# A change to a kernel

A Trainium2 kernel in raw Bass for eight cores. Each change is traced through the code before it is run; then its result is given, and at the end why.

## The inputs

From the reference program:

~~~python
D_MODEL = 2048
BATCH = 1
SEQ = 256
DEPTH = 1
DEC_BATCH = 8
DEC_SEQ = 4
PAST_LEN = 2048
PAGE_SIZE = 128
HEAD_DIM = 128
MLSTM_HEADS = 8
GDN_HEADS = 8
MLSTM_WIDTH = MLSTM_HEADS * HEAD_DIM
GDN_WIDTH = GDN_HEADS * HEAD_DIM
MIX_WIDTH = MLSTM_WIDTH + GDN_WIDTH
CONV_W = 4
N_META = 16
CHUNK = 64
D_FF = -(-8 * D_MODEL // (3 * 256)) * 256
EPS = 1e-6
IN_SIZES = (MLSTM_WIDTH,) * 4 + (MLSTM_HEADS,) * 2 + (GDN_WIDTH,) * 4 + (GDN_HEADS,) * 2
IN_COLS = sum(IN_SIZES)
kernel_name = "hymba_mlstm_gdn_decode_step"
_drawn_inputs = setup_inputs
def setup_inputs(seed: int = 0) -> dict:
    key = jax.random.key(seed)
    ks = jax.random.split(key, 32)
    f32 = jnp.float32
    nrm = lambda k, shape, s: jax.random.normal(k, shape, f32) * s
    gain = lambda k, shape: 1.0 + 0.05 * jax.random.normal(k, shape, f32)
    dt = jnp.exp(jax.random.uniform(ks[20], (DEPTH, GDN_HEADS), f32, np.log(1e-3), np.log(1e-1)))
    return {
        "x_prompt": nrm(ks[0], (BATCH, SEQ, D_MODEL), 1.0),
        "x_sample": nrm(ks[1], (DEC_BATCH, DEC_SEQ, D_MODEL), 1.0),
        "state_mlstm_C": nrm(ks[2], (DEPTH, DEC_BATCH, MLSTM_HEADS, HEAD_DIM, HEAD_DIM), 0.1),
        "state_mlstm_n": nrm(ks[3], (DEPTH, DEC_BATCH, MLSTM_HEADS, HEAD_DIM), 0.5),
        "state_mlstm_m": 2.0 + nrm(ks[4], (DEPTH, DEC_BATCH, MLSTM_HEADS), 1.0),
        "state_gdn_S": nrm(ks[5], (DEPTH, DEC_BATCH, GDN_HEADS, HEAD_DIM, HEAD_DIM), 0.05),
        "state_gdn_conv": nrm(ks[6], (DEPTH, DEC_BATCH, CONV_W - 1, 3 * GDN_WIDTH), 0.5),
        "meta_tokens": nrm(ks[7], (N_META, D_MODEL), 1.0),
        "norm_pre_mix": gain(ks[8], (DEPTH, D_MODEL)),
        "norm_post_mix": gain(ks[9], (DEPTH, D_MODEL)),
        "norm_pre_ffn": gain(ks[10], (DEPTH, D_MODEL)),
        "norm_post_ffn": gain(ks[11], (DEPTH, D_MODEL)),
        "w_in": nrm(ks[12], (DEPTH, D_MODEL, IN_COLS), D_MODEL ** -0.5),
        "mlstm_b_i": nrm(ks[13], (DEPTH, MLSTM_HEADS), 0.1),
        "mlstm_b_f": 3.0 + nrm(ks[14], (DEPTH, MLSTM_HEADS), 0.5),
        "mlstm_norm": gain(ks[15], (DEPTH, MLSTM_HEADS, HEAD_DIM)),
        "gdn_conv_w": nrm(ks[16], (DEPTH, CONV_W, 3 * GDN_WIDTH), CONV_W ** -0.5),
        "gdn_A_log": jnp.log(jax.random.uniform(ks[17], (DEPTH, GDN_HEADS), f32, 1.0, 16.0)),
        "gdn_dt_bias": jnp.log(jnp.expm1(dt)),
        "gdn_norm": gain(ks[18], (DEPTH, GDN_HEADS, HEAD_DIM)),
        "w_out": nrm(ks[19], (DEPTH, MIX_WIDTH, D_MODEL), MIX_WIDTH ** -0.5),
        "w_gate_up": nrm(ks[21], (DEPTH, D_MODEL, 2 * D_FF), D_MODEL ** -0.5),
        "w_down": nrm(ks[22], (DEPTH, D_FF, D_MODEL), D_FF ** -0.5),
    }
def setup_inputs(seed=0):
    import zlib
    import numpy as np
    out = dict(_drawn_inputs(seed))
    spreads = {}
    factors = {}
    for name, (base, spread) in spreads.items():
        noise = np.random.default_rng([zlib.crc32(name.encode()), seed]).standard_normal(out[name].shape)
        drawn = base * np.exp(spread * noise) if base else spread * noise
        out[name] = __import__('jax').numpy.asarray(drawn.astype(out[name].dtype))
    for name, factor in factors.items():
        out[name] = (out[name] * factor).astype(out[name].dtype)
    return out
~~~

## The kernel

This version passes the check below. Parts that the changes do not touch are left out, as marked.

~~~python
from contextlib import ExitStack
import numpy as np
import concourse.bass as bass
from concourse import mybir
F32 = mybir.dt.float32
F32R = mybir.dt.float32r
U8 = mybir.dt.uint8
ALU = mybir.AluOpType
ACT = mybir.ActivationFunctionType
CORES = 8
P = 128
D = 2048
KT = D // P
H = 8
# ... lines 15 to 18 left out
OWN = OWN_P + DEC
# ... lines 20 to 27 left out
LO = 64
# ... lines 29 to 55 left out
    return sum(n for _, _, n in extents(lv))
# ... lines 57 to 103 left out
class Steps:
    def __init__(self, sem, names):
        self.sem, self.names, self.done = sem, names.split(), 0
    def at(self, it, name):
        return it * len(self.names) + self.names.index(name) + 1
    def step(self, name):
        assert self.names[self.done % len(self.names)] == name, (name, self.names[self.done % len(self.names)])
        self.done += 1
        return self.sem, 1
def need(eng, *steps):
    for c, it, name in steps:
        if it >= 0:
            eng.wait_ge(c.sem, c.at(it, name))
U_OUT = 8 * H
U_FF = U_OUT + KT
# ... lines 119 to 122 left out
_at = FF_ORDER.index
# ... lines 124 to 128 left out
UNITS = U_FF + len(FF_ORDER)
OUT_ORDER = [x for h in range(H) for x in (h, H + h)]
T0, T3, GK, GV, MK, MV = 0, 3, 4, 5, 6, 7
DONE = [2, 4, 6, 8, 16, 24, 32, 40]
# ... lines 133 to 140 stand in the diff
    for u in range(UNITS):
        if u == U_OUT + early:
            turn = list(range(early, early + late)) + turn
            last += [U_OUT - 1] * late
# ... lines 145 to 153 left out
MIX_AT = U_FF + RAW_SLOTS + LATE_RAW
STATES_AT = (MIX_AT + 1, MIX_AT + 2)
RAW_PLACES = RAW_SLOTS + LATE_RAW + 1 + len(STATES_AT)
RAW_AT, RAW_BEFORE = places(RAW_SLOTS, LATE_RAW, (MIX_AT,) + STATES_AT)
RAW_USE = [RAW_AT[:u + 1].count(RAW_AT[u]) for u in range(UNITS)]
HI_AHEAD = HI_SLOTS
SPLIT = [u for u in range(UNITS) if is_split(u)]
HI_COUNT = {u: n + 1 for n, u in enumerate(SPLIT)}
# ... lines 162 to 167 stand in the diff
FIRST_ROUND = ["cols"] + ROUND
LAST_ROUND = [x + (x + 1) // 2 if isinstance(x, int) else x for x in ROUND]
ROUNDS = [FIRST_ROUND] + [ROUND] * (H - 2) + [LAST_ROUND]
def parts_before(order):
# ... lines 172 to 180 left out
def build_layer(nc, A, O):
    with ExitStack() as ctx:
        def sb(name, shape, dt=F32, c=ctx):
            return c.enter_context(nc.sbuf_tensor(name, shape, dt))
        def sem(name):
            return ctx.enter_context(nc.semaphore(name))
        raw_w = ExitStack()
        raw = [sb(f"raw{i}", [P, 2048], F32, raw_w) for i in range(RAW_SLOTS)]
# ... lines 189 to 198 left out
        x_own = sb("x_own", [P, KT, OWN], F32, late_w)
        late_w.close()
        ctx.enter_context(nc.sbuf_tensor("u_room", [P, max(KT * TU, (LATE_RAW - 1) * 2048 + KT * OWN)], F32))
        early = ExitStack()
        u_own = sb("u_own", [P, KT, LO + HQ], F32R, early)
        head_sel = sb("head_sel", [H, H, P], F32, early)
        early.close()
        raw.append(sb(f"raw{len(raw)}", [P, 2048], F32, early))
        early.close()
        wlo.append(sb(f"wlo{len(wlo)}", [P, 2048], F32R, early))
        early.close()
        ctx.enter_context(nc.sbuf_tensor("early_room", [P, KT * (LO + HQ) + H * P], F32))
        wg = ExitStack()
# ... lines 212 to 217 stand in the diff
        eps_c = sb("eps_c", [P, 2])
        convw = sb("convw", [P, TAPS * 3 * H])
        conv_in = sb("conv_in", [P, 3, H, HALO])
        conv_out = sb("conv_out", [P, 3, H, 2 * HALO])
# ... lines 222 to 237 left out
        def C(name, rows=P):
            a, b = CONST_AT[name]
            return cst[0:rows, a:b]
        ident, ones, mean = C("ident"), C("ones"), C("mean")
# ... lines 242 to 248 left out
        sq = m_("sq", [P, T + OWN])
# ... lines 250 to 263 left out
        osq, g_mix, gates_zo, g_gate = l_("osq", [P, OWN]), l_("g_mix", [P, OWN]), l_("gates_zo", [P, 2, OWN]), l_("g_gate", [P, OWN])
# ... lines 265 to 267 left out
        hm, hsq, m_mix = l_("hm", [P, P]), l_("hsq", [P, P]), l_("m_mix", [P, OWN])
# ... lines 269 to 279 left out
        x_t = sb("x_t", [P, KT, TU], F32, x_ctx)
        x_ctx.close()
        f_ctx = ExitStack()
        f_ = lambda name, shape, dt=F32: sb(name, shape, dt, f_ctx)
        y_rows = f_("y_rows", [LO + OWN, D])
        u2 = f_("u2", [P, KT, LO + OWN], F32R)
# ... lines 286 to 292 stand in the diff
        extra_w.close()
        wlo.append(sb(f"wlo{len(wlo)}", [P, 2048], F32R, f_ctx))
        f_ctx.close()
        raw += raw_states
# ... lines 297 to 304 left out
        psum = ctx.enter_context(nc.psum_tensor("psum", [P, 8, 512], F32))
        raw_in = [sem(f"raw_in{i}") for i in range(RAW_PLACES)]
        last_in = [sem(f"last_in{i}") for i in range(LAST_PARTS)]
        hi_done, lo_done, unit_done = sem("hi_done"), sem("lo_done"), sem("unit_done")
        x_in = [sem(f"x_in{i}") for i in range(4)]
        norms_in, const_in, small_in, joins_in, gates_in, states_in, x_own_in = (sem(n) for n in (
            "norms_in", "const_in", "small_in", "joins_in", "gates_in", "states_in", "x_own_in"))
        stored, states_out, y_stored, ffn_pads = sem("stored"), sem("states_out"), sem("y_stored"), sem("ffn_pads")
        a_pool = Steps(sem("a_pool"), "eps upad sq0 sq1 once zst zcs pads")
        a_act = Steps(sem("a_act"), "sq2 sq3 uo ln r rc0 rc1 ea abs exp ln1 bexp iexp em eg end wl kh")
        a_dve = Steps(sem("a_dve"), "xn0 xn1 xn2 xn3 ulo gates z0 z1 z2 z3 li0 li1 yf0 yf1 yf2 an lf lb sp lfv lgv bsc gsc c t8 mx ng msc rown it wlp wls ngg kh0 kh1 kh2 kh3"
                      + " gb gown egi nb bc mo joins cols")
        a_pe = Steps(sem("a_pe"), "gates ss rc sel cols")
        ev = Steps(sem("ev"), "t tqq tqs tqz tqm")
        kv = Steps(sem("kv"), "gk gv mk mv")
        n_pe = Steps(sem("n_pe"), "tq")
        n_pool = Steps(sem("n_pool"), "padq pad save saveq samp sampq")
        n_conv = Steps(sem("n_conv"), " ".join(f"c{c}{i}" for c in "qkv" for i in range(TAPS)))
        n_dve = Steps(sem("n_dve"), "kp ks qp qs vp vs")
        n_act = Steps(sem("n_act"), "k1 k2 k3 esq v1 v2 v3")
        lvs = range(1, LEVELS)
        g_pe = Steps(sem("g_pe"), names_in(ROUND, False))
        g_act = Steps(sem("g_act"), "ln rs decx deco z1 z2 z3 vb0 vb1 vb2 osq oln ors mixhi")
        g_dve = Steps(sem("g_dve"), "bct e0 e1 e2 eo kn qn qeg nat qkd u0 t0 p1 t1 u1 kh0 kh1 p2 t2 u2 kh2 kh3 p3 t3 u3 p4 t4 u4 gate p5 t5 u5 p6 u6"
                      " w0 s1 x1 w1 s2 x2 w2 ss sp omul omix mixlo")
        g_pool = Steps(sem("g_pool"), "ui")
# ... lines 331 to 344 stand in the diff
            return lo_done, LO_COUNT[u]
        def parts_of(u):
            w = LAST_W if u == UNITS - 1 else 2048
            return [(a, a + w) for a in range(0, 2048, w)]
        def arrival(u, n):
            return (last_in[n], 16) if u == UNITS - 1 else (raw_in[RAW_AT[u]], 16 * RAW_USE[u])
        def split_hi(act, u):
            if HI_BEFORE[u] >= 0:
                act.wait_ge(unit_done, HI_BEFORE[u] + 1)
            for n, (a, b) in enumerate(parts_of(u)):
                act.wait_ge(*arrival(u, n))
                act.activation(whi[HI_AT[u]][:, a:b], raw[RAW_AT[u]][:, a:b], ACT.Copy).then_inc(hi_done, 1)
        def split_lo(eng, u):
            for n, (a, b) in enumerate(parts_of(u)):
                eng.wait_ge(hi_done, HI_COUNT[u] + n)
                eng.tensor_tensor(wlo[RAW_AT[u]][:, a:b], raw[RAW_AT[u]][:, a:b], whi[HI_AT[u]][:, a:b].bitcast(F32),
                                  ALU.subtract).then_inc(lo_done, 1)
        def split_half(dve, u, half):
            dve.wait_ge(hi_done, HI_COUNT[u])
            at = slice(1024 * half, 1024 * half + 1024)
            ins = dve.tensor_tensor(wlo[RAW_AT[u]][:, at], raw[RAW_AT[u]][:, at], whi[HI_AT[u]][:, at].bitcast(F32), ALU.subtract)
            if half:
                ins.then_inc(lo_done, 1)
# ... lines 368 to 380 left out
        by8 = lambda t: t[:, :, :].rearrange("p (b k) t -> p b k t", b=2)
        banks8 = lambda b: psum[:, b:b + 2, 0:8 * OWN].rearrange("p b (k t) -> p b k t", k=8)
        weights8 = lambda n: norms[:, n * KT:n * KT + KT].rearrange("p (b k) -> p b k", b=2).unsqueeze(3).to_broadcast([P, 2, 8, OWN])
        each_tile = lambda t: t[:, :].unsqueeze(1).to_broadcast([P, KT, OWN])
# ... lines 385 to 388 left out
        def _(sp):
            for q in range(4):
                sp.dma_start(x_t[:, 4 * q:4 * q + 4, :], A["x_t"][:, 4 * q:4 * q + 4, :]).then_inc(x_in[q], 16)
            sp.dma_start(wg_raw[:, :, :], A["w_gates"]).then_inc(gates_in, 16)
            for u in range(UNITS):
                if u == 5:
                    sp.dma_start(states[:, :, :], A["states"]).then_inc(states_in, 16)
                if u == MIX_AT:
                    sp.wait_ge(ffn_pads, 1)
                if u in STATES_AT:
                    sp.wait_ge(states_out, 16 * 2 * H)
                if RAW_BEFORE[u] >= 0:
                    sp.wait_ge(unit_done, RAW_BEFORE[u] + 1)
                if u < U_OUT:
                    src = A["w_in"][u]
                elif u < U_FF:
                    src = A["w_out"][OUT_ORDER[u - U_OUT]]
                else:
                    kind, g, i = FF_ORDER[u - U_FF]
                    src = A["w_gate_up"][8 * g + i] if kind == "gu" else A["w_down"][4 * g + i]
                for n, (a, b) in enumerate(parts_of(u)):
                    sp.dma_start(raw[RAW_AT[u]][:, a:b], src[:, a:b]).then_inc(arrival(u, n)[0], 16)
                if u == 1:
                    for dst, name in ((convw, "convw"), (conv_in, "conv_in"), (head_sel, "head_sel"), (row_c, "scan"),
                                      (valid, "valid"), (bias8, "bias8"), (mp, "m_in")):
                        src = A[name]
                        sp.dma_start(dst[tuple(slice(None) for _ in src.shape)], src).then_inc(small_in, 16)
                if RAW_BEFORE[u] == U_OUT - 1 > RAW_BEFORE[u - 1]:
# ... lines 417 to 426 stand in the diff
            pool.memset(r_own[:, :], 0.0)
            pool.memset(eps_c[:, 1:2], 1.0).then_inc(*a_pool.step("eps"))
            pool.memset(u_own[:, :, HQ:LO].bitcast(F32), 0.0).then_inc(*a_pool.step("upad"))
            for q in (0, 1):
                need(pool, (a_dve, 0, f"xn{q}"))
                pool.tensor_tensor(four(x_t, q), four(x_t, q), four(x_t, q), ALU.mult).then_inc(*a_pool.step(f"sq{q}"))
            need(pool, (a_pe, 0, "ss"))
            pool.memset(mix[:, :, OWN:LO].bitcast(F32), 0.0).then_inc(*a_pool.step("once"))
# ... lines 435 to 439 left out
            def cached_rows(h):
                need(pool, (n_conv, h - 1, "cv3"))
                pool.wait_ge(small_in, 16 * SMALL)
                pool.tensor_copy(stage_q[:, HALO + OWN_P:2 * HALO + OWN_P], conv_in[:, 0, h, :]).then_inc(*n_pool.step("padq"))
                pool.tensor_copy(stage[:, :, SAMPLE_AT - HALO:SAMPLE_AT], conv_in[:, 1:3, h, :]).then_inc(*n_pool.step("pad"))
            def last_rows(h):
                need(pool, (kv, h, "gv"))
                pool.tensor_copy(conv_out[:, 1:3, h, 0:HALO], stage[:, :, NP:NP + HALO]).then_inc(*n_pool.step("save"))
                pool.tensor_copy(conv_out[:, 0, h, 0:HALO], stage_q[:, OWN_P:OWN_P + HALO]).then_inc(*n_pool.step("saveq"))
                pool.tensor_copy(conv_out[:, 1:3, h, HALO:], stage[:, :, STAGE_W - HALO:STAGE_W]).then_inc(*n_pool.step("samp"))
                pool.tensor_copy(conv_out[:, 0, h, HALO:], stage_q[:, HQ:HQ + HALO]).then_inc(*n_pool.step("sampq"))
            def identities(h):
                need(pool, (g_pe, h - 1, "w2"))
                pool.tensor_tensor(uinv[:, 0:T], C("ident3"), C("ident3"), ALU.mult).then_inc(*g_pool.step("ui"))
            def store_states(h):
                need(pool, (g_dve, h, "sp"), (m_dve, h, "cn"))
                pool.dma_start(O["states"][:, h, :], states[:, h, :]).then_inc(states_out, 16)
                pool.dma_start(O["p_states"][:, h, :], p_states[:, h, :]).then_inc(states_out, 16)
# ... lines 458 to 464 left out
            pool.dma_start(O["m"], m_out[:, :]).then_inc(stored, 16)
# ... lines 466 to 476 left out
            pool.memset(h_st[:, :, :, OWN:LO].bitcast(F32), 0.0).then_inc(ffn_pads, 1)
            need(pool, (n_pool, H - 1, "sampq"))
            pool.dma_start(O["conv"], conv_out[:, :, :, :]).then_inc(stored, 16)
        @block.scalar
        def _(act):
            act.add_instruction(mybir.InstLoadActFuncSet(name=nc.get_next_instruction_name(), act_func_set_id=EXP_LN_SET,
                                                         engine=mybir.EngineType.Activation))
            act.dma_start(norms[:, :], A["norms"]).then_inc(norms_in, 16)
            act.dma_start(cst[:, :], A["table"]).then_inc(const_in, 16)
            def runner(own, it):
                def s(name, out, in_, fn, *needs, dep=True, **kw):
                    need(act, *needs)
                    if dep and own.done:
                        act.wait_ge(own.sem, own.done)
                    act.activation(out, in_, fn, **kw).then_inc(*own.step(name))
# ... lines 492 to 504 left out
            def own_rows(h):
                act.wait_ge(unit_done, 8 * h + T3 + 1)
# ... lines 507 to 541 left out
            split_hi(act, 9)
            swish(0, "k")
            squares_kq(0)
            split_hi(act, 10)
            swish(0, "v")
            split_hi(act, 11)
            def filling(h):
                hi = lambda g, i: (lambda: split_hi(act, 8 * g + i))
                todo = []
                if h + 1 < H:
                    todo += [(6, hi(h + 2, 0)), (9, hi(h + 2, 1)), (21, hi(h + 2, 2)), (27, hi(h + 2, 3)), (DONE[T3], lambda: own_rows(h + 1)),
# ... lines 553 to 559 stand in the diff
                        todo.pop(0)[1]()
                return go
            for h in range(H):
                go = filling(h)
# ... lines 564 to 566 left out
                g("ln", sq[:, :], b4[:, 0:T + OWN], ACT.Ln, (g_pe, h, "ss"), bias=eps)
                g("rs", sq[:, :], sq[:, :], ACT.Exp, scale=-0.5)
                g("decx", dec[:, :], dec[:, :], ACT.Exp, (g_dve, h, "e2"), dep=False)
                g("deco", dec_own[:, :], dec_own[:, :], ACT.Exp, (g_dve, h, "eo"), dep=False)
# ... lines 571 to 583 left out
                m("v2", v_tok[0:OWN, 2, 0:P], b7[0:OWN, 2 * P:3 * P], ACT.Copy, dep=False)
                go(PARTS_BEFORE["m_num"])
                m("absd", den[0:OWN, :], b7[0:OWN, P:CN], ACT.Abs, (m_pe, h, "num"), (m_dve, h - 1, "mix"))
                go(PARTS_BEFORE["x1"])
                m("hsq", hsq[0:OWN, :], hm[0:OWN, :], ACT.Square, (m_dve, h, "h"), dep=False, accum_out=h_sum[0:OWN, :])
                m("ln", h_sum[0:OWN, :], h_sum[0:OWN, :], ACT.Ln, scale=1.0 / P, bias=eps_c[0:OWN, 0:1])
                m("rs", h_sum[0:OWN, :], h_sum[0:OWN, :], ACT.Exp, scale=-0.5)
                go(PARTS_BEFORE["o"])
                g("osq", osq[:, :], b4[:, P + OWN:P + 2 * OWN], ACT.Square, (g_pe, h, "o"), (g_dve, h - 1, "omul"), dep=False)
                go(PARTS_BEFORE["ms"])
# ... lines 594 to 601 stand in the diff
            def squares_of_rows(s, rows_at, at, pe_steps):
# ... lines 603 to 626 stand in the diff
                if kind == "gu" and j == 7:
                    act.wait_ge(unit_done, u + 1)
                    s("g", gu_rows[:, 0, :], psum[0:LO + OWN, 0, :], ACT.Copy, (f_pe, g - 1, "sel"), (o_act, 0, "r2"), dep=False,
                      scale=r_ffn[0:LO + OWN, :])
                if u + HI_AHEAD < UNITS:
                    split_hi(act, u + HI_AHEAD)
                if i in HIDDEN_AT:
# ... lines 634 to 636 left out
                    s("e", fe[:, :, :], gt, ACT.Exp, (f_pe, gg, "sel"), (f_dve, gg - 1, "a"), scale=-1.0)
                    s("l", fe[:, :, :], fe[:, :, :], ACT.Ln, bias=one)
                    s("s", fe[:, :, :], fe[:, :, :], ACT.Exp, scale=-1.0)
                    if gg >= 2:
                        act.wait_ge(unit_done, down_done(gg - 2))
# ... lines 642 to 647 left out
        def _(pe):
            def mm(out, a, b, start=True, stop=True):
                return pe.matmul(out, a, b, start=start, stop=stop, skip_group_check=True)
            def all_tokens(out, w, k, start, stop):
                return pe.matmul(out, w, u_all[:, k, :], start=start, stop=stop)
            def own_tokens(bank, x, n, unit, at, start, stop):
                mm(psum[0:LO + n, bank, :], x[:, 0:LO + n], w_hi(unit, at, at + 512), start, False)
                return mm(psum[0:n, bank, :], x[:, 0:n], w_lo(unit, at, at + 512), False, stop)
            pe.wait_ge(const_in, 16)
            def squares(q):
# ... lines 658 to 669 left out
            squares(3).then_inc(*a_pe.step("ss"))
            def unit_part(h, part):
                i = next(i for i in range(8) if part < DONE[i])
                n, at = 8 * h + i, part - (DONE[i - 1] if i else 0)
                if i <= T3:
                    if at == 0:
                        pe.wait_ge(*lo_of(n))
# ... lines 677 to 681 left out
                    if at == 1:
                        ins.then_inc(unit_done, 1)
                    return
                bank = 0 if i in (GK, MK) else 1
                if at == 0:
                    pe.wait_ge(*arrival(n, 0))
                    need(pe, *{GK: [(kv, h - 1, "mk")], GV: [(kv, h - 1, "mv")], MK: [(kv, h, "gk")], MV: [(kv, h, "gv")]}[i])
                for k in (2 * at, 2 * at + 1):
                    ins = all_tokens(psum[:, bank, 0:TU], raw[RAW_AT[n]][:, k * P:k * P + P], k, k == 0, k == KT - 1)
                if at == 7:
                    ins.then_inc(unit_done, 1)
            def transpose_own(h):
                need(pe, (ev, h, "t"))
                for q in range(4):
                    ins = mm(psum[:, 2, q * HQ:q * HQ + HQ], q_rows[:, q * P:q * P + P], C("sel", LO + HQ))
                ins.then_inc(*n_pe.step("tq"))
# ... lines 698 to 709 stand in the diff
            for at in (0, LO):
                ins = mm(psum[at:at + HQ, 3, TU:TU + 1], r_all[0:1, TU - HQ:TU], ones[0:1, 0:1])
            ins.then_inc(*a_pe.step("rc"))
            need(pe, (a_dve, 0, "gates"), (a_act, 0, "rc1"))
            for q in range(4):
                ins = mm(psum[0:H, 3 + q, 0:TU], ident[0:4 * H, q * H:q * H + H], gates[:, :])
            ins.then_inc(*a_pe.step("sel"))
# ... lines 717 to 727 left out
            def round_steps(h):
# ... lines 729 to 733 left out
                def ss():
                    need(pe, (n_act, h, "esq"), (g_dve, h - 1, "omul"), (a_dve, 0, "cols"))
                    mm(b4[:, 0:T + OWN], ones, sq[:, :]).then_inc(*g_pe.step("ss"))
                def bc():
                    need(pe, (g_dve, h - 1, "w2"), (a_dve, 0, "egi"), (a_act, 0, "kh"))
                    pe.wait_ge(small_in, 16 * SMALL)
                    mm(b5[:, 0:B_W], head_sel[:, h, :], rows_b[:, :]).then_inc(*g_pe.step("bc"))
                def kk():
# ... lines 742 to 744 left out
                    mm(b4[0:OWN, T:T + OWN], kn[:, tokens(2)], qn[:, :]).then_inc(*g_pe.step("kk"))
# ... lines 746 to 783 left out
                def w0():
                    need(pe, (g_act, h, "vb2"), (g_dve, h, f"u{LEVELS - 1}"))
                    mm(b5[:, 0:P], uinv[:, 0:P], vb_tok[:, 0, :]).then_inc(*g_pe.step("w0"))
                def s1():
                    need(pe, (g_dve, h, "w0"))
                    mm(b6[:, 0:P], kh_tok[:, 0, :], wv[:, 0, :]).then_inc(*g_pe.step("s1"))
                def x1():
                    need(pe, (g_dve, h, "s1"))
                    mm(b4[:, 0:P], kn[:, P:2 * P], chunk[:, 0, :]).then_inc(*g_pe.step("x1"))
                def w1():
                    need(pe, (g_dve, h, "x1"))
                    mm(b5[:, P:2 * P], uinv[:, P:2 * P], vb_tok[:, 1, :]).then_inc(*g_pe.step("w1"))
                def s2():
                    need(pe, (g_dve, h, "w1"))
                    mm(b6[:, P:2 * P], kh_tok[:, 1, :], wv[:, 1, :]).then_inc(*g_pe.step("s2"))
                def x2():
# ... lines 800 to 802 left out
                    mm(b4[OWN_P:OWN, 0:P], kn[:, OWN0 + OWN_P:T], S_in).then_inc(*g_pe.step("x2"))
                def w2():
                    need(pe, (g_dve, h, "x2"))
                    mm(b5[0:OWN, 2 * P:3 * P], uinv[0:OWN, 2 * P:T], vb_tok[0:OWN, 2, :]).then_inc(*g_pe.step("w2"))
                def o():
                    need(pe, (g_dve, h, "w2"))
                    a = P + OWN
                    mm(b4[:, a:a + OWN], wv[0:OWN, 2, :], dec_own[0:OWN, :], True, False)
                    mm(b4[:, a:a + OWN_P], chunk[:, 1, :], qeg[:, 0:OWN_P], False, False)
                    mm(b4[:, a + OWN_P:a + OWN], S_in, qeg[:, OWN_P:OWN], False, True).then_inc(*g_pe.step("o"))
                def st():
                    mm(b6[:, 2 * P:3 * P], kh_tok[0:OWN, 2, :], wv[0:OWN, 2, :])
                    mm(b6[:, 3 * P:4 * P], kh_tok[0:OWN, 3, :], wv[0:OWN, 2, :]).then_inc(*g_pe.step("st"))
                def ms():
                    need(pe, (g_act, h, "osq"))
                    mm(b4[:, P + 2 * OWN:P + 3 * OWN], mean, osq[:, :]).then_inc(*g_pe.step("ms"))
# ... lines 819 to 833 left out
                def m_num():
# ... lines 835 to 838 left out
                    mm(b7[OWN_P:OWN, 0:CN], qi[:, :], states[:, h, 0:CN], False, True).then_inc(*m_pe.step("num"))
                def m_st():
# ... lines 841 to 843 left out
                    mm(b7[:, CN:2 * CN], kw[0:OWN, 3, :], v_tok[0:OWN, 2, :]).then_inc(*m_pe.step("st"))
# ... lines 845 to 847 left out
                steps = dict(cols=token_columns, ss=ss, bc=bc, kk=kk, trv=trv, trk=trk, w0=w0, s1=s1, x1=x1, w1=w1, s2=s2, x2=x2, w2=w2, o=o, st=st, ms=ms,
# ... lines 849 to 852 left out
            for h in range(H):
                last = h == H - 1
                steps, part = round_steps(h), 0
                for x in ROUNDS[h]:
                    if not isinstance(x, int):
                        steps[x]()
                        continue
                    for part in range(part, min(part + x, 4 * (KT - 2) if last else DONE[MV])):
                        if last:
                            out_part(part // 4, part % 4)
                        else:
                            if part == TQ_AT:
# ... lines 865 to 886 stand in the diff
                    for j in range(4):
                        ins = mm(psum[:, 2 + half, j * OWN:j * OWN + OWN], gu_rows[:, half, j * P:j * P + P], C("sel", LO + OWN)[:, 0:OWN])
                ins.then_inc(*f_pe.step("sel"))
            for i, (kind, g, j) in enumerate(FF_ORDER):
# ... lines 891 to 896 stand in the diff
                        k = 2 * j + kk
                        for half in range(2):
                            ins = own_tokens(half, u2[:, k, :], OWN, u, 1024 * kk + 512 * half, k == 0, k == KT - 1)
                else:
                    if j == 0:
                        need(pe, (f_dve, g, "lo"))
                    for n in range(4):
                        if n and u == UNITS - 1:
                            ins.then_inc(unit_done, 1)
                            lo, count = lo_of(u)
# ... lines 907 to 920 stand in the diff
            def runner(own, it):
                def s(name, op, *args, dep=True, **kw):
                    if dep and own.done:
                        dve.wait_ge(own.sem, own.done)
                    op(*args, **kw).then_inc(*own.step(name))
# ... lines 926 to 986 left out
            def take(h, i):
                dve.wait_ge(unit_done, 8 * h + i + 1)
# ... lines 989 to 1040 left out
            split_lo(dve, 11)
            take(0, MV)
            def filling(h):
                lo = lambda g, i, half: (lambda: split_half(dve, 8 * g + i, half))
                conv = lambda g, c, taps: (lambda: convolve(g, c, taps))
                todo = []
                if h + 1 < H:
                    todo += [(8, lo(h + 2, 0, 0)), (10, lo(h + 2, 0, 1)), (11, lo(h + 2, 1, 0)), (13, lo(h + 2, 1, 1)),
                             (22, lo(h + 2, 2, 0)), (24, lo(h + 2, 2, 1)), (31, lo(h + 2, 3, 0)), (34, lo(h + 2, 3, 1)),
                             (14, conv(h + 1, "q", range(TAPS))), (17, lambda: take(h + 1, GK)), (18, conv(h + 1, "k", (0, 1))),
                             (19, conv(h + 1, "k", (2, 3))), (23, lambda: silu(h + 1, "k")), (25, lambda: take(h + 1, GV)),
# ... lines 1052 to 1059 stand in the diff
                        todo.pop(0)[1]()
                return go
            for h in range(H):
                go, before = filling(h), parts_before(ROUNDS[h])
                b4, b5, b6, b7 = (psum[:, n, :] for n in (4, 5, 6, 7))
                g, m = runner(g_dve, h), runner(m_dve, h)
                PT, UT = 0, T // 2
                col = lambda t, q, rows=P: cols[0:rows, t, q, h:h + 1]
                kept = lambda k, n=OWN: bct[:, k:k + n]
                cap_own = lambda t: C("cap_own")[:, t * OWN:t * OWN + OWN]
                group = lambda n: C("group", OWN)[:, n:n + 1]
# ... lines 1071 to 1177 left out
                g("ss", stt, states[:, h, CN:CNS], states[:, h, CN:CNS], kept(K_EG + OWN - 1, 1), b6[:, 3 * P:4 * P], ALU.mult, ALU.add, dep=False)
                g("sp", stt, p_states[:, h, CN:CNS], chunk[:, 1, :], kept(K_EG + OWN_P - 1, 1), b6[:, 2 * P:3 * P], ALU.mult, ALU.add, dep=False)
                need(dve, (m_pe, h, "st"))
                m("cp", copy, p_states[:, h, 0:CN], b7[:, 0:CN], dep=False)
                m("cn", stt, states[:, h, 0:CN], states[:, h, 0:CN], kept(K_IN + DEC - 1, 1), b7[:, CN:2 * CN], ALU.mult, ALU.add, dep=False)
                go(before["ms"])
                need(dve, (g_act, h, "ors"))
                g("omul", stt, g_mix[:, :], b4[:, P + OWN:P + 2 * OWN], norms[:, 4 * KT + H + h:4 * KT + H + h + 1], osq[:, :], ALU.mult, ALU.mult, dep=False)
                g("omix", tt, g_mix[:, :], g_mix[:, :], g_gate[:, :], ALU.mult)
                need(dve, (m_pe, h, "tro"))
                m("mix", stt, m_mix[:, :], b7[:, TRO:TRO + OWN], norms[:, 4 * KT + h:4 * KT + h + 1], gates_zo[:, 1, :], ALU.mult, ALU.mult, dep=False)
                go(before["m_tro"] + 4)
                need(dve, (g_act, h, "mixhi"))
                g("mixlo", tt, mix[:, H + h, LO:LO + OWN], g_mix[:, :], mix[:, H + h, 0:OWN].bitcast(F32), ALU.subtract, dep=False)
# ... lines 1192 to 1218 stand in the diff
                if kind == "gu" and j == 7:
                    dve.wait_ge(unit_done, u + 1)
                    need(dve, (f_pe, g - 1, "sel"))
                    need(dve, (o_act, 0, "r2"))
                    runner(f_dve, g)("u", ts, gu_rows[:, 1, :], psum[0:LO + OWN, 1, :], r_ffn[0:LO + OWN, :], None, ALU.mult, dep=False)
                if i in HIDDEN_AT:
# ... lines 1225 to 1228 left out
                    s("a", tt, fa[:, :, :], fe[:, :, :], by_j(2), ALU.mult)
                    s("h", tt, fh[:, :, :], fa[:, :, :], by_j(3), ALU.mult)
                    need(dve, (f_act, gg, "hi"))
                    s("lo", tt, h_st[:, gg % 2, :, LO:LO + OWN], fh[:, :, :], h_st[:, gg % 2, :, 0:OWN].bitcast(F32), ALU.subtract)
                if u + HI_AHEAD < UNITS:
                    split_lo(dve, u + HI_AHEAD)
            e = runner(e_dve, 0)
# ... lines 1236 to 1247 stand in the diff
def lay_out(inputs):
    g = lambda name: np.asarray(inputs[name])
    table, _, joins, scan, head_sel = constant_tables()
    w = g("w_in")[0]
# ... lines 1252 to 1291 left out
def put_together(results):
    y = [r["y_t"].transpose(1, 0, 2).reshape(D, OWN).T for r in results]
    C = lambda s: s[:, :, 0:P].transpose(1, 0, 2)
# ... lines 1295 to 1304 left out
def kernel(**inputs):
# ... lines 1306 to 1310 left out
    O = {name: nc.dram_tensor(f"out_{name}", shape, F32, kind="ExternalOutput").ap() for name, shape in OUTPUTS.items()}
# ... lines 1312 to 1314 left out
~~~

## The check

Each version is built for the chip and then run in the instruction-level simulator with its race detector on. The run must end, and the outputs must be finite and agree with the reference within bounds. A version can fail by a data race, a semaphore race, a deadlock, NaN or inf, wrong values, a read of memory that it has not written, or a refusal by the build. The simulator fills memory that was never written with NaN and refuses most reads of bytes that still belong to an earlier tile. The race detector takes semaphore waits and drains, with what follows from them, as order. Queue order serves between TensorE's matmuls and transposes, except in the row-tile case below; on another engine it does not order a compute instruction's write after an earlier compute instruction's read, whatever the distance. It also counts as data races, when nothing orders them, two engines on one PSUM bank and 32-partition quadrant, reads included; two matmuls from different row tiles of one tiling mode into one bank and quadrant; and two Pool instructions in which different Q7 cores both read or both write the same 16 partitions, the cores being counted from each operand's start partition. A wait on an engine's compute instruction covers its earlier compute instructions. Most reads of SBUF or PSUM bytes last written under another tensor's name are refused, padding included.

## Change 1, to the kernel above

~~~diff
--- before.py
+++ after.py
@@ -133,8 +133,9 @@
 TQ_AT = 10
 RAW_SLOTS, HI_SLOTS = 8, 4
 LATE_RAW = 3
+PLAIN_OUT = (5, 8, 11, 13)
 def is_split(u):
-    return u >= U_OUT or u % 8 <= T3
+    return u % 8 <= T3 if u < U_OUT else u - U_OUT not in PLAIN_OUT
 def places(early, late, extra=()):
     where, before, last = [], [], [-1] * early
     turn = list(range(early))
@@ -162,6 +163,7 @@
 HI_AT = {u: n % HI_SLOTS for n, u in enumerate(SPLIT)}
 HI_BEFORE = {u: SPLIT[n - HI_SLOTS] if n >= HI_SLOTS else -1 for n, u in enumerate(SPLIT)}
 LO_COUNT = HI_COUNT
+OUT_TURN = {u - U_OUT: 4 * (HI_BEFORE[u] - U_OUT) + 4 for u in range(U_OUT, U_FF + 2) if is_split(u) and HI_BEFORE[u] >= U_OUT}
 ROUND = ["bc", "ss", 2, "kk", "trk", 2, "p1", 1, "q1", 2, "p2", 1, "q2", 3, "p3", 1, "q3", "trv", "m_trk", "m_sc", 2,
          "p4", 1, "q4", 3, "p5", 1, "q5", "m_trv", 2, "p6", 1, "q6", "m_num", 2,
          "w0", 1, "s1", 1, "x1", 2, "w1", 1, "s2", 1, "x2", 2, "w2", 1, "o", "st", "m_st", 2, "ms", "m_tro", 99]
@@ -212,6 +214,8 @@
         wg_raw = sb("wg_raw", [P, KT, 4 * H], F32, wg)
         wg.close()
         mix = sb("mix", [P, KT, LO + OWN], F32R)
+        mix_plain = sb("mix_plain", [P, len(PLAIN_OUT), OWN])
+        plain_at = lambda k: PLAIN_OUT.index(OUT_ORDER.index(k)) if OUT_ORDER.index(k) in PLAIN_OUT else None
         cst = sb("cst", [P, CONST_W])
         joins = sb("joins", [P, 2 * LEVELS, T // 2], U8)
         norms = sb("norms", [P, 4 * KT + 2 * H])
@@ -286,7 +290,7 @@
         h_st = f_("h_st", [P, 2, 4, LO + OWN], F32R)
         gu_rows = f_("gu_rows", [LO + OWN, 2, 512])
         x1, zw, zsq = f_("x1", [P, KT, OWN]), f_("zw", [P, KT, OWN]), f_("zsq", [P, KT, OWN])
-        zr, sums, sums2 = f_("zr", [P, OWN]), f_("sums", [P, OWN]), f_("sums2", [P, LO + OWN])
+        zr, sums, sums2 = f_("zr", [P, OWN]), f_("sums", [P, 2, OWN]), f_("sums2", [P, LO + OWN])
         fe, fa, fh = f_("fe", [P, 4, OWN]), f_("fa", [P, 4, OWN]), f_("fh", [P, 4, OWN])
         extra_w = ExitStack()
         raw.append(sb(f"raw{len(raw)}", [P, 2048], F32, extra_w))
@@ -331,14 +335,15 @@
         m_pe = Steps(sem("m_pe"), names_in(ROUND, True))
         m_act = Steps(sem("m_act"), "exp v01 v2 absd hsq ln rs mixhi")
         m_dve = Steps(sem("m_dve"), "e0 e1 e2 kw0 kw1 kw2 kw3 pm qi dmax drec h hr cp cn mix mixlo")
-        o_act = Steps(sem("o_act"), "rows0 rows2 sq0 sq1 ln r uhi sqx ln2 r2")
-        o_dve = Steps(sem("o_dve"), "rows1 rows3 sum zw zr x1 uw ulo sum2 sum3")
+        o_act = Steps(sem("o_act"), "rows0 rows2 sq0 sq1 ln r uhia uhib sqx ln2 r2")
+        o_dve = Steps(sem("o_dve"), "rows1 rows3 suma zwa sumb zwb zra xa uwa zrb xb uloa uwb ulob sum2 sum3")
+        o_bank = Steps(sem("o_bank"), "b0 b1 b2")
         o_pe = Steps(sem("o_pe"), "sel0 sel1 sel2 sel3 ss ss2")
         f_act = Steps(sem("f_act"), "g e l s hi")
         f_dve = Steps(sem("f_dve"), "u a h lo")
         f_pe = Steps(sem("f_pe"), "sel")
         e_act = Steps(sem("e_act"), "rows0 rows2 sq0 sq1 ln r")
-        e_dve = Steps(sem("e_dve"), "rows1 rows3 sum zw zr y")
+        e_dve = Steps(sem("e_dve"), "rows1 rows3 suma zwa sumb zwb zra ya zrb yb")
         e_pe = Steps(sem("e_pe"), "sel0 sel1 sel2 sel3 ss")
         block = ctx.enter_context(nc.Block())
         def lo_of(u):
@@ -417,10 +422,11 @@
                     sp.dma_start(x_own[:, :, :], A["x_own"]).then_inc(x_own_in, 16)
                 if u == 4:
                     sp.dma_start(join_masks[:, :, :], A["joins"]).then_inc(joins_in, 16)
-            need(sp, (e_dve, 0, "y"))
-            sp.dma_start(O["y_t"], zw[:, :, :]).then_inc(y_stored, 16)
+            for n, name in enumerate("ab"):
+                need(sp, (e_dve, 0, "y" + name))
+                sp.dma_start(O["y_t"][:, 8 * n:8 * n + 8, :], zw[:, 8 * n:8 * n + 8, :]).then_inc(y_stored, 16)
             sp.wait_ge(stored, 16 * 2)
-            sp.wait_ge(y_stored, 16)
+            sp.wait_ge(y_stored, 16 * 2)
         @block.gpsimd
         def _(pool):
             pool.memset(eps_c[:, 0:1], EPS)
@@ -553,7 +559,7 @@
                              (TQ_AT + 1, lambda: own_columns(h + 1)), (20, lambda: swish(h + 1, "k")), (24, lambda: squares_kq(h + 1)),
                              (28, lambda: swish(h + 1, "v"))]
                 else:
-                    todo += [(4 * x - 12, lambda x=x: split_hi(act, U_OUT + x)) for x in range(HI_AHEAD, KT + 2)]
+                    todo += [(OUT_TURN[x], lambda x=x: split_hi(act, U_OUT + x)) for x in OUT_TURN]
                 todo.sort(key=lambda x: x[0])
                 def go(n):
                     while todo and todo[0][0] <= n:
@@ -594,8 +600,9 @@
                 g("oln", osq[:, :], b4[:, P + 2 * OWN:P + 3 * OWN], ACT.Ln, (g_pe, h, "ms"), bias=eps)
                 g("ors", osq[:, :], osq[:, :], ACT.Exp, scale=-0.5)
                 go(PARTS_BEFORE["m_tro"] + 4)
-                g("mixhi", mix[:, H + h, 0:OWN], g_mix[:, :], ACT.Copy, (g_dve, h, "omix"), dep=False)
-                m("mixhi", mix[:, h, 0:OWN], m_mix[:, :], ACT.Copy, (m_dve, h, "mix"), dep=False)
+                mix_hi = lambda k: mix[:, k, 0:OWN] if plain_at(k) is None else mix_plain[:, plain_at(k), :]
+                g("mixhi", mix_hi(H + h), g_mix[:, :], ACT.Copy, (g_dve, h, "omix"), dep=False)
+                m("mixhi", mix_hi(h), m_mix[:, :], ACT.Copy, (m_dve, h, "mix"), dep=False)
                 go(99)
             def half(t, n):
                 return t[:, 8 * n:8 * n + 8, :]
@@ -603,24 +610,26 @@
                 for n in (0, 2):
                     if rows_at:
                         act.wait_ge(unit_done, UNITS + n)
+                    else:
+                        need(act, (o_bank, 0, f"b{n}"))
                     s(f"rows{n}", y_rows[:, 512 * n:512 * n + 512], psum[0:LO + OWN, rows_at + n, :], ACT.Copy, dep=False)
                 for n in range(2):
                     s(f"sq{n}", half(zsq, n), psum[:, at + n, 0:8 * OWN].rearrange("p (k t) -> p k t", k=8), ACT.Square,
                       (pe_steps, 0, f"sel{2 * n + 1}"), dep=False)
             o = runner(o_act, 0)
-            act.wait_ge(unit_done, U_FF)
             need(act, (n_pool, H - 1, "sampq"))
             squares_of_rows(o, 0, 4, o_pe)
             o("ln", zr[:, :], psum[:, 6, 0:OWN], ACT.Ln, (o_pe, 0, "ss"), scale=1.0 / KT, bias=eps)
             o("r", zr[:, :], zr[:, :], ACT.Exp, scale=-0.5)
-            o("uhi", u2[:, :, 0:OWN], zw[:, :, :], ACT.Copy, (o_dve, 0, "uw"))
+            for n, half_name in enumerate("ab"):
+                o("uhi" + half_name, half(u2, n)[:, :, 0:OWN], half(zw, n), ACT.Copy, (o_dve, 0, "uw" + half_name), dep=False)
             o("sqx", zsq[:, :, :], x1[:, :, :], ACT.Square, dep=False)
             for u in range(U_FF - 2, U_FF):
                 split_hi(act, u + HI_AHEAD)
             for i, (kind, g, j) in enumerate(FF_ORDER):
                 u = U_FF + i
                 s = runner(f_act, g)
-                if i == 2:
+                if i == 5:
                     rows = slice(0, LO + OWN)
                     o("ln2", r_ffn[rows, :], psum[rows, 6, 0:1], ACT.Ln, (o_pe, 0, "ss2"), scale=1.0 / KT, bias=eps_c[rows, 0:1])
                     o("r2", r_ffn[rows, :], r_ffn[rows, :], ACT.Exp, scale=-0.5)
@@ -698,12 +707,17 @@
             def out_part(x, bank):
                 u = U_OUT + x
                 if bank == 0:
-                    pe.wait_ge(*lo_of(u))
+                    pe.wait_ge(*(lo_of(u) if is_split(u) else arrival(u, 0)))
                 h = x // 2
                 need(pe, (g_dve, h, "mixlo"), (m_dve, h, "mixlo"), (kv, H - 1, "mv"), (ev, H - 1, "tqm"), (a_pool, 0, "once"))
-                ins = own_tokens(bank, mix[:, OUT_ORDER[x], :], OWN, u, 512 * bank, x == 0, x == KT - 1)
+                if is_split(u):
+                    ins = own_tokens(bank, mix[:, OUT_ORDER[x], :], OWN, u, 512 * bank, x == 0, x == KT - 1)
+                else:
+                    ins = mm(psum[0:OWN, bank, :], mix_plain[:, PLAIN_OUT.index(x), :], raw[RAW_AT[u]][:, 512 * bank:512 * bank + 512], False, False)
                 if bank == 3:
                     ins.then_inc(unit_done, 1)
+                elif x == KT - 1:
+                    ins.then_inc(*o_bank.step(f"b{bank}"))
             for part in range(DONE[T0]):
                 unit_part(0, part)
             need(pe, (a_act, 0, "r"))
@@ -865,22 +879,25 @@
                                 transpose_own(h + 1)
                             unit_part(h + 1, part)
                         part += 1
-            for x in (KT - 2, KT - 1):
-                for bank in range(4):
+            def to_channels(n, bank, counter, act_rows, dve_rows):
+                need(pe, (dve_rows if n % 2 else act_rows, 0, f"rows{n}"))
+                for k in range(4 * n, 4 * n + 4):
+                    ins = mm(psum[:, bank + k // 8, (k % 8) * OWN:(k % 8) * OWN + OWN], y_rows[:, k * P:k * P + P], C("sel", LO + OWN)[:, 0:OWN])
+                ins.then_inc(*counter.step(f"sel{n}"))
+            def mean_square(bank, counter, dve_steps):
+                for half in "ab":
+                    need(pe, (dve_steps, 0, "sum" + half))
+                    ins = mm(psum[:, bank, 0:OWN], mean, sums[:, "ab".index(half), :], half == "a", half == "b")
+                ins.then_inc(*counter.step("ss"))
+            for bank in range(4):
+                for x in (KT - 2, KT - 1):
                     out_part(x, bank)
-            def to_channels(bank, counter, act_rows, dve_rows):
-                for n in range(4):
-                    need(pe, (dve_rows if n % 2 else act_rows, 0, f"rows{n}"))
-                    for k in range(4 * n, 4 * n + 4):
-                        ins = mm(psum[:, bank + k // 8, (k % 8) * OWN:(k % 8) * OWN + OWN], y_rows[:, k * P:k * P + P], C("sel", LO + OWN)[:, 0:OWN])
-                    ins.then_inc(*counter.step(f"sel{n}"))
-            def mean_square(bank, counter, name):
-                mm(psum[:, bank, 0:OWN], mean, sums[:, :]).then_inc(*counter.step(name))
-            to_channels(4, o_pe, o_act, o_dve)
-            need(pe, (o_dve, 0, "sum"))
-            mean_square(6, o_pe, "ss")
+                if bank >= 2:
+                    to_channels(bank - 2, 4, o_pe, o_act, o_dve)
+            for n in (2, 3):
+                to_channels(n, 4, o_pe, o_act, o_dve)
+            mean_square(6, o_pe, o_dve)
             pe.wait_ge(ffn_pads, 1)
-            need(pe, (o_dve, 0, "ulo"))
             def hidden(g):
                 need(pe, (f_act, g, "g"), (f_dve, g, "u"), (f_dve, g - 1, "h"))
                 for half in range(2):
@@ -891,6 +908,8 @@
                 u = U_FF + i
                 pe.wait_ge(*lo_of(u))
                 if kind == "gu":
+                    if g == 0 and j in (0, 4):
+                        need(pe, (o_dve, 0, "uloa" if j == 0 else "ulob"))
                     if j == 0:
                         need(pe, (f_act, g - 1, "g"), (f_dve, g - 1, "u"))
                     for kk in range(2):
@@ -907,14 +926,14 @@
                             pe.wait_ge(lo, count + n)
                         ins = own_tokens(4 + n, h_st[:, g % 2, j, :], OWN, u, 512 * n, g == 0 and j == 0, g == FG - 1 and j == 3)
                 ins.then_inc(unit_done, 1)
-                if i == 1:
+                if i == 4:
                     need(pe, (o_dve, 0, "sum3"))
                     mm(psum[0:LO + OWN, 6, 0:1], sums2[:, :], mean[:, 0:1]).then_inc(*o_pe.step("ss2"))
                 if i in HIDDEN_AFTER:
                     hidden(HIDDEN_AFTER[i])
-            to_channels(0, e_pe, e_act, e_dve)
-            need(pe, (e_dve, 0, "sum"))
-            mean_square(2, e_pe, "ss")
+            for n in range(4):
+                to_channels(n, 0, e_pe, e_act, e_dve)
+            mean_square(2, e_pe, e_dve)
         @block.vector
         def _(dve):
             copy, tt, ts, stt = dve.tensor_copy, dve.tensor_tensor, dve.tensor_scalar, dve.scalar_tensor_tensor
@@ -1052,8 +1071,8 @@
                              (26, conv(h + 1, "v", (0, 1))), (27, conv(h + 1, "v", (2, 3))), (30, lambda: silu(h + 1, "v")),
                              (33, lambda: take(h + 1, MK)), (99, lambda: take(h + 1, MV))]
                 else:
-                    todo += [(4 * x - 11 + 2 * half, lambda x=x, half=half: split_half(dve, U_OUT + x, half))
-                             for x in range(HI_AHEAD, KT + 2) for half in range(2)]
+                    todo += [(OUT_TURN[x] + 1 + 2 * half, lambda x=x, half=half: split_half(dve, U_OUT + x, half))
+                             for x in OUT_TURN if x < KT for half in range(2)]
                 todo.sort(key=lambda x: x[0])
                 def go(n):
                     while todo and todo[0][0] <= n:
@@ -1192,27 +1211,44 @@
                 need(dve, (m_act, h, "mixhi"))
                 m("mixlo", tt, mix[:, h, LO:LO + OWN], m_mix[:, :], mix[:, h, 0:OWN].bitcast(F32), ALU.subtract, dep=False)
                 go(99)
-            def sum_squares(s, name, out):
-                s(name, dve.tensor_reduce, out, zsq[:, :, :].rearrange("p k t -> p t k"), mybir.AxisListType.X, ALU.add, dep=False)
+            def half(t, n):
+                return t[:, 8 * n:8 * n + 8, :]
+            def sum_squares(s, name, out, squares):
+                s(name, dve.tensor_reduce, out, squares.rearrange("p k t -> p t k"), mybir.AxisListType.X, ALU.add, dep=False)
+            half_bank = lambda b: psum[:, b, 0:8 * OWN].rearrange("p (k t) -> p k t", k=8)
+            half_weights = lambda n, h: norms[:, n * KT + 8 * h:n * KT + 8 * h + 8].unsqueeze(2).to_broadcast([P, 8, OWN])
+            half_tile = lambda t: t[:, :].unsqueeze(1).to_broadcast([P, 8, OWN])
+            def squares_and_weights(s, steps, bank, weights):
+                for n, name in enumerate("ab"):
+                    need(dve, (steps, 0, f"sq{n}"))
+                    sum_squares(s, "sum" + name, sums[:, n, :], half(zsq, n))
+                    s("zw" + name, tt, half(zw, n), half_bank(bank + n), half_weights(weights, n), ALU.mult, dep=False)
             o = runner(o_dve, 0)
+            need(dve, (n_pool, H - 1, "sampq"))
+            split_half(dve, U_FF, 0)
+            need(dve, (o_bank, 0, "b1"))
+            o("rows1", copy, y_rows[:, 512:1024], psum[0:LO + OWN, 1, :], dep=False)
+            split_half(dve, U_FF, 1)
             dve.wait_ge(unit_done, U_FF)
-            need(dve, (n_pool, H - 1, "sampq"))
-            for n in (1, 3):
-                o(f"rows{n}", copy, y_rows[:, 512 * n:512 * n + 512], psum[0:LO + OWN, n, :], dep=False)
-            need(dve, (o_act, 0, "sq1"))
-            sum_squares(o, "sum", sums[:, :])
-            o("zw", tt, by8(zw), banks8(4), weights8(1), ALU.mult, dep=False)
+            o("rows3", copy, y_rows[:, 1536:2048], psum[0:LO + OWN, 3, :], dep=False)
+            squares_and_weights(o, o_act, 4, 1)
             need(dve, (o_act, 0, "r"))
-            o("zr", tt, zw[:, :, :], zw[:, :, :], each_tile(zr), ALU.mult)
             dve.wait_ge(x_own_in, 16)
-            o("x1", tt, x1[:, :, :], zw[:, :, :], x_own[:, :, :], ALU.add)
-            o("uw", tt, by8(zw), by8(x1), weights8(2), ALU.mult)
-            need(dve, (o_act, 0, "uhi"))
-            o("ulo", tt, u2[:, :, LO:LO + OWN], zw[:, :, :], u2[:, :, 0:OWN].bitcast(F32), ALU.subtract)
+            o("zra", tt, half(zw, 0), half(zw, 0), half_tile(zr), ALU.mult)
+            o("xa", tt, half(x1, 0), half(zw, 0), half(x_own, 0), ALU.add)
+            o("uwa", tt, half(zw, 0), half(x1, 0), half_weights(2, 0), ALU.mult)
+            o("zrb", tt, half(zw, 1), half(zw, 1), half_tile(zr), ALU.mult, dep=False)
+            o("xb", tt, half(x1, 1), half(zw, 1), half(x_own, 1), ALU.add)
+            need(dve, (o_act, 0, "uhia"))
+            o("uloa", tt, half(u2, 0)[:, :, LO:LO + OWN], half(zw, 0), half(u2, 0)[:, :, 0:OWN].bitcast(F32), ALU.subtract, dep=False)
+            o("uwb", tt, half(zw, 1), half(x1, 1), half_weights(2, 1), ALU.mult, dep=False)
+            split_lo(dve, U_FF + 1)
+            need(dve, (o_act, 0, "uhib"))
+            o("ulob", tt, half(u2, 1)[:, :, LO:LO + OWN], half(zw, 1), half(u2, 1)[:, :, 0:OWN].bitcast(F32), ALU.subtract, dep=False)
+            split_lo(dve, U_FF + 2)
             need(dve, (o_act, 0, "sqx"))
-            sum_squares(o, "sum2", sums2[:, 0:OWN])
-            sum_squares(o, "sum3", sums2[:, LO:LO + OWN])
-            split_lo(dve, U_FF + 2)
+            sum_squares(o, "sum2", sums2[:, 0:OWN], zsq[:, :, :])
+            o("sum3", copy, sums2[:, LO:LO + OWN], sums2[:, 0:OWN])
             split_lo(dve, U_FF + 3)
             for i, (kind, g, j) in enumerate(FF_ORDER):
                 u = U_FF + i
@@ -1236,12 +1272,11 @@
             for n in (1, 3):
                 dve.wait_ge(unit_done, UNITS + n)
                 e(f"rows{n}", copy, y_rows[:, 512 * n:512 * n + 512], psum[0:LO + OWN, 4 + n, :], dep=False)
-            need(dve, (e_act, 0, "sq1"))
-            sum_squares(e, "sum", sums[:, :])
-            e("zw", tt, by8(zw), banks8(0), weights8(3), ALU.mult)
+            squares_and_weights(e, e_act, 0, 3)
             need(dve, (e_act, 0, "r"))
-            e("zr", tt, zw[:, :, :], zw[:, :, :], each_tile(zr), ALU.mult)
-            e("y", tt, zw[:, :, :], zw[:, :, :], x1[:, :, :], ALU.add)
+            for n, name in enumerate("ab"):
+                e("zr" + name, tt, half(zw, n), half(zw, n), half_tile(zr), ALU.mult, dep=False)
+                e("y" + name, tt, half(zw, n), half(zw, n), half(x1, n), ALU.add)
 OUTPUTS = {"y_t": (P, KT, OWN), "states": (P, H, CNS), "p_states": (P, H, CNS), "conv": (P, 3, H, 2 * HALO), "m": (H, 2)}
 def by_tiles(w):
     return w.reshape(KT, P, w.shape[1]).transpose(1, 0, 2)
~~~

### Trace

1. The diff, hunk by hunk.
- `PLAIN_OUT = (5, 8, 11, 13)`; `is_split` turns false for those four output units, so SPLIT, HI_COUNT, HI_AT and HI_BEFORE shift.
- `OUT_TURN` gives the part at which each later unit is split.
- New tensor `mix_plain` [P, 4, OWN] F32; `plain_at` maps a mix index k to its slot.
- `sums` becomes [P, 2, OWN].
- Step names change in o_act, o_dve, e_dve; new semaphore `o_bank`.
- The y store becomes two DMAs; the last wait is 32.
- ScalarE: `OUT_TURN` filling; `mix_hi` sends the copy to `mix` or `mix_plain`; rows wait on `o_bank`; the `uhi` copy is halved; `ln2` moves to i == 5.
- TensorE: plain units use one fp32 matmul; the last two units run bank by bank; `to_channels` is split; `ulo` waits move into the gate units.
- VectorE: U_FF and U_FF+1 lose their filling; the tail is rewritten in halves a and b.

2. Ring numbers. Split output units, as x = u - U_OUT, are 0,1,2,3,4,6,7,9,10,12,14,15, then 16,17 and on. With HI_SLOTS = 4, HI_BEFORE gives 4→0, 6→1, 7→2, 9→3, 10→4, 12→6, 14→7, 15→9, 16→10, 17→12. OUT_TURN is 4, 8, 12, 16, 20, 28, 32, 40, 44, 52. Units 0 to 3 are split by `hi(h + 2, i)` at h = 6 (8 * 8 = U_OUT). Each `split_hi` waits `unit_done, HI_BEFORE[u] + 1`, so the slot reuse is ordered. VectorE takes x < 16 in the filling, then 16, 17, 18, 19 in the tail: the order of HI_COUNT, so `lo_of` counts agree.

3. Can TensorE get ahead of a plain unit's data? `pe.wait_ge(*(lo_of(u) if is_split(u) else arrival(u, 0)))` waits for the full 16 * RAW_USE of that place. The matmul has both operands fp32, stationary OWN columns, moving 512, output one bank. It runs with start False between units that already opened the group with x == 0. Legal and covered.

4. Who writes the plain stationary operand? `mix_hi(H + h)` and `mix_hi(h)` write `mix_plain` for k = OUT_ORDER[x]. OUT_ORDER alternates h, H + h, so x = 5 gives k = 10, x = 8 gives k = 4, x = 11 gives k = 13, x = 13 gives k = 14. `plain_at(10)` is 0 and TensorE reads `PLAIN_OUT.index(5)` = 0, so the slots match. The order to TensorE comes through `mixlo`, which waits on `mixhi`.

5. What does `mixlo` read now? The VectorE lines stand unchanged: `g("mixlo", tt, mix[:, H + h, LO:LO + OWN], g_mix[:, :], mix[:, H + h, 0:OWN].bitcast(F32), ALU.subtract, dep=False)`, and the same with `mix[:, h, 0:OWN]` for m. Trips by hand:
- h = 0: k = 8 and 0, both split. `mixhi` wrote `mix[:, 8, 0:OWN]` and `mix[:, 0, 0:OWN]`. Good.
- h = 1: k = 9 and 1 are split as well. Good.
- h = 2: k = 10 is plain. `mixhi` wrote `mix_plain[:, 0, :]`; `mixlo` still reads `mix[:, 10, 0:OWN]`.
- h = 4 reads `mix[:, 4, ...]`, h = 5 reads k = 13, h = 6 reads k = 14, all in the same way; h = 7 is sound.

6. Is `mix[:, 10, 0:OWN]` written by something else? The printed pool memset is `mix[:, :, OWN:LO]`, which stops short of columns 0 to OWN. The other printed writers of `mix` are `mixhi`, now diverted, and `mixlo`, which writes LO on. Pool lines 435 to 439 are not printed, but the passing version had `mixhi` as the writer of those columns. The only tensor printed in the closed `wg` stack is `wg_raw`, 16 * 32 * 4 = 2048 bytes per partition. Row k = 10 starts at 10 * (64 + OWN) * 4, which is at least 2560 bytes, beyond it. So these bytes are never written and hold NaN. The subtraction reads them at head 2, on any schedule.

7. Does the NaN reach an output? `mixlo` would store it into `mix[:, 10, LO:]`. `own_tokens` on `mix` is skipped for x = 5, so TensorE never consumes it. The outputs would escape, but the read of unwritten memory remains, and the check counts that read as a failure.

8. The last two units bank by bank. `b0` fires on x = 15, bank 0, and ScalarE reads bank 0 while TensorE writes bank 1. VectorE reads bank 1 after `b1`. `b2` serves bank 2, and `unit_done, U_FF` serves bank 3. `to_channels(0)` writes bank 4 after `rows0`. Its earlier readers, `oln` and `omul`, precede the last `mixlo` that TensorE waited on. No cycle: from TensorE the ScalarE and VectorE rows need only earlier work, and the other waits ahead of them, `sampq` and `hi_done`, do not need the rows.

9. The second half of the tail. VectorE issues `uwa`, `zrb` (dep=False), `xb` (waits through zrb), then `need(dve, (o_act, 0, "uhia"))`, `uloa` (dep=False), and `uwb` with dep=False. `uwb` reads `half(x1, 1)`, written by `xb`, and overwrites `half(zw, 1)`, read by `xb`. What wait covers `xb`? ScalarE's `uhia` waits for `uwa` only, which is before `xb`. `split_lo(dve, U_FF + 1)` comes after `uwb`. Nothing closes it. The Trainium skill's VectorE page says the pipeline flush does not make a same-engine read-after-write safe. This is an unordered pair, hence a second fault, far later in time.

10. The e tail. `zra` is dep=False and reads `zw` half a. It follows ScalarE `r`, which needs `ss`, which needs `sumb`, issued after `zwa`; so `zwa` is covered. `ya` waits for everything up to `zra`, which includes `zwb`, so `zrb` is ordered. The DMA halves follow `ya` and `yb`.

11. Gate units. j = 0 waits `uloa` and reads k 0 to 7 through j = 3; j = 4 waits `ulob` for k 8 to 15. `uhib` lies before `ulob`. `sums` halves are written before `ss` and read by TensorE behind `suma` and `sumb`. `ss2` at i == 4 precedes `ln2` at i == 5. This closes.

12. Space. `mix_plain` adds 4 * OWN * 4 bytes and `sums` one more OWN row. The total cannot be formed from the printed lines.

13. Weighing. Two faults stand. The `mixlo` read of `mix[:, 10, 0:OWN]` is certain and comes at head 2, before any tail work. The `xb` and `uwb` pair is a race in the output tail, met only afterwards. Any NaN from `mixlo` would be a consequence of the unwritten read, so the read ranks first. The forecast is a read of memory never written.

Verdict before the run: it reads memory that it has not written, or goes out of bounds (chance of passing: 3 in 100).

### Result

The version read memory that it had not written, or went out of bounds.

~~~text
RuntimeError: Attempt to read data for sbuf tensor mix (id: 39) accessed memory that's uninitialized
~~~

## Trying a fix

Steps 5 and 6 found the refused read of `mix` (id 39): plain heads' `mixlo` needs the high part in `mix_plain`, while its count must remain. Step 9 found `uwb` unordered after `xb`; it needs its default wait. Both are mended.

~~~diff
--- before.py
+++ after.py
@@ -1208,7 +1208,8 @@
                 go(before["m_tro"] + 4)
                 need(dve, (g_act, h, "mixhi"))
-                g("mixlo", tt, mix[:, H + h, LO:LO + OWN], g_mix[:, :], mix[:, H + h, 0:OWN].bitcast(F32), ALU.subtract, dep=False)
+                hi_part = lambda k: mix[:, k, 0:OWN].bitcast(F32) if plain_at(k) is None else mix_plain[:, plain_at(k), :]
+                g("mixlo", tt, mix[:, H + h, LO:LO + OWN], g_mix[:, :], hi_part(H + h), ALU.subtract, dep=False)
                 need(dve, (m_act, h, "mixhi"))
-                m("mixlo", tt, mix[:, h, LO:LO + OWN], m_mix[:, :], mix[:, h, 0:OWN].bitcast(F32), ALU.subtract, dep=False)
+                m("mixlo", tt, mix[:, h, LO:LO + OWN], m_mix[:, :], hi_part(h), ALU.subtract, dep=False)
                 go(99)
             def half(t, n):
@@ -1242,5 +1243,5 @@
             need(dve, (o_act, 0, "uhia"))
             o("uloa", tt, half(u2, 0)[:, :, LO:LO + OWN], half(zw, 0), half(u2, 0)[:, :, 0:OWN].bitcast(F32), ALU.subtract, dep=False)
-            o("uwb", tt, half(zw, 1), half(x1, 1), half_weights(2, 1), ALU.mult, dep=False)
+            o("uwb", tt, half(zw, 1), half(x1, 1), half_weights(2, 1), ALU.mult)
             split_lo(dve, U_FF + 1)
             need(dve, (o_act, 0, "uhib"))
~~~

Each `mixlo` now reads what its own `mixhi` wrote and still counts, so TensorE's waits hold. For a plain head it writes an unused difference. `uwb` waits through `uloa`, hence for `xb`, and neither waits on `uwb`, so no cycle arises. No space is added. The risk is a fault in the rewritten output tail, in overlays set by unprinted lines, that the first failure hid; the printed order shows none, so passing is likely. Chance of passing: 82 in 100.

The patched version passed the check.

The run confirms that the bad read is gone and that the counts still close; the patched version was not run on a chip. The patch cures the read. For the four plain mix indices `mixlo` still computes a difference that nobody uses, and it could be dropped if its step is kept. The wait of `uwb` was not tested alone. It also waits for `uloa`, more than the pair needs.

## Why change 1 failed

The deciding rule is the check's own: memory that was never written may not be read by a VectorE instruction such as this subtraction, even where the result goes unused. Before the change every `mixhi` wrote the columns of `mix` that its `mixlo` then read.

For `uwb` the rule is the check's too: on one VectorE queue waits and drains, with what follows from them, count as order. Before the change `uw` waited for `x1` through its default wait.

By the code, a chip would likely be unharmed by the first fault: `out_part` does not use `mix` for a plain unit, and `mix_plain` holds the right values behind the same chain of waits. Not run.

The trace in hindsight. Step 5 decided it: the trips by hand found k = 10 at h = 2, where `mixhi` and `mixlo` name different tensors. Recounted, k = 10, 4, 13, 14, OUT_TURN from 4 to 52, and 2048 against at least 2560 bytes hold.

Step 6 leaned in part on the unprinted pool lines, and the result settles that nothing there had written the columns that were read. Step 9's second fault was not reached by the failing run. The patched version adds the missing wait of `uwb` together with the other mend, so its pass does not show whether the check would have refused that pair; by the printed lines no wait ordered it.

To carry over. When a change sends a write to a new tensor for some loop indices, look up every reader of the old columns and run those same indices through it, even where the reader's result is no longer used.
